# A change to a kernel

A Trainium2 kernel in raw Bass. Each change is traced through the code before it is run; then its result is given, and at the end why.

## The inputs

From the reference program:

~~~python
D_MODEL = 2048
BATCH = 1
SEQ = 256
DEPTH = 1
DEC_BATCH = 8
DEC_SEQ = 8
PAST_LEN = 2048
PAGE_SIZE = 128
HEAD_DIM = 128
FOX_HEADS = 8
FOX_WIDTH = FOX_HEADS * HEAD_DIM
NSA_HEADS = 8
NSA_KV_GROUPS = 2
HEADS_PER_GROUP = NSA_HEADS // NSA_KV_GROUPS
NSA_WIDTH = NSA_HEADS * HEAD_DIM
KV_WIDTH = NSA_KV_GROUPS * HEAD_DIM
N_NSA_BRANCHES = 3
N_MIXERS = 2
CMP_BLOCK = 32
CMP_STRIDE = 16
SEL_BLOCK = 64
N_SELECT = 16
N_LOCAL_SEL = 2
WINDOW = 512
N_GROUPS = 4
EXPERTS_PER_GROUP = 8
N_EXPERTS = N_GROUPS * EXPERTS_PER_GROUP
TOP_K_IN_GROUP = 2
D_FF_EXPERT = 256
ROPE_THETA = 10000.0
NORM_EPS = 1e-6
Q_BLOCK = 128
SEL_Q_BLOCK = 32
POOL_NUM = 5
POOL_DEN = 4
NEG_INF = -1e30
FORCE_SCORE = 1e9
IN_SIZES = (FOX_WIDTH, FOX_WIDTH, FOX_WIDTH, FOX_HEADS, NSA_WIDTH, KV_WIDTH, KV_WIDTH, KV_WIDTH, KV_WIDTH, KV_WIDTH, KV_WIDTH, NSA_HEADS * N_NSA_BRANCHES, N_MIXERS * D_MODEL)
IN_COLS = sum(IN_SIZES)
kernel_name = 'fox_nsa_gated_hybrid_hier_moe_step'
F32 = jnp.float32
~~~

The reference program's inputs, by name, type and shape:

~~~text
x_prompt: float32 [1, 256, 2048]
x_sample: float32 [8, 8, 2048]
cache_fox_k: float32 [1, 160, 128, 8, 128]
cache_fox_v: float32 [1, 160, 128, 8, 128]
cache_fox_logf: float32 [1, 160, 128, 8]
cache_cmp_k: float32 [1, 160, 128, 2, 128]
cache_cmp_v: float32 [1, 160, 128, 2, 128]
cache_slc_k: float32 [1, 160, 128, 2, 128]
cache_slc_v: float32 [1, 160, 128, 2, 128]
cache_win_k: float32 [1, 8, 512, 2, 128]
cache_win_v: float32 [1, 8, 512, 2, 128]
page_table: int32 [8, 16]
norm_mix: float32 [1, 2048]
w_in: float32 [1, 2048, 9760]
fox_f_bias: float32 [1, 8]
fox_q_norm: float32 [1, 128]
fox_k_norm: float32 [1, 128]
nsa_q_norm: float32 [1, 128]
nsa_k_norm: float32 [1, 128]
cmp_pos_k: float32 [1, 32, 128]
cmp_w1_k: float32 [1, 4096, 128]
cmp_w2_k: float32 [1, 128, 128]
cmp_pos_v: float32 [1, 32, 128]
cmp_w1_v: float32 [1, 4096, 128]
cmp_w2_v: float32 [1, 128, 128]
nsa_gate_bias: float32 [1, 24]
w_up_fox: float32 [1, 1024, 2048]
w_up_nsa: float32 [1, 1024, 2048]
w_out: float32 [1, 2048, 2048]
norm_ffn: float32 [1, 2048]
w_router_group: float32 [1, 2048, 4]
b_router_group: float32 [1, 4]
w_router_expert: float32 [1, 2048, 32]
b_router_expert: float32 [1, 32]
w_gate_e: float32 [1, 32, 2048, 256]
w_up_e: float32 [1, 32, 2048, 256]
w_down_e: float32 [1, 32, 256, 2048]
~~~

## The kernel

This version passes the check below. Parts that the changes do not touch are left out, as marked.

~~~python
from contextlib import ExitStack
import numpy as np
import concourse.bass as bass
from concourse import mybir
FP32 = mybir.dt.float32
I32 = mybir.dt.int32
ALU = mybir.AluOpType
ACT = mybir.ActivationFunctionType
AX = mybir.AxisListType
P = 128
DM = 2048
KD = DM // P
TP, NB, NT = 256, 8, 8
TS = NB * NT
T = TP + TS
FH, G, R = 8, 2, 4
H = G * R
PAGES, PAST = 16, 2048
NPHYS = 160
WIN = 512
CBLK, CSTR, SELB, NSEL = 32, 16, 64, 16
NC_S = (PAST + NT - CBLK) // CSTR + 1
NC_P = (TP - CBLK) // CSTR + 1
# ... lines 24 to 37 left out
C_LAYOUT = [("ident", P), ("ones", P), ("rot", P), ("tri", P), ("pageoff", P), ("cos", T), ("sin", T),
            ("causal", 384), ("cmpmask", 2 * NC_P), ("cmpvis", 2 * NC_P),
            ("newtri", TS), ("ofseq", TS), ("cover", NSB), ("before", NSB * NSB),
            ("blockof", PAGES * P), ("row_of", P), ("row_win", P), ("row_new", NT), ("row_rep", 32)]
C_AT = {}
# ... lines 43 to 48 left out
P_LAYOUT = [("norm_mix", KD), ("norm_ffn", KD), ("gain", NQK), ("smallbias", 1), ("pos_k", CBLK), ("pos_v", CBLK),
            ("w2_k", P), ("w2_v", P)]
P_AT = {}
_at = 0
for _name, _n in P_LAYOUT:
    P_AT[_name] = (_at, _n)
    _at += _n
P_COLS = _at
class Chain:
    def __init__(self, eng, sem):
        self.eng, self.sem, self.n = eng, sem, 0
    def __call__(self, ins):
        ins.then_inc(self.sem, 1)
        self.n = self.n + 1
        self.eng.wait_ge(self.sem, self.n)
# ... lines 64 to 67 left out
class Pieces:
    def __init__(self, region):
        self.region, self.at = region, 0
    def __call__(self, *shape):
        n = int(np.prod(shape[1:]))
        assert self.at + n <= self.region.shape[1], "the region is full"
        ap = self.region[0:shape[0], self.at:self.at + n]
        self.at += n
# ... lines 76 to 80 left out
class Mem:
    def __init__(self, nc, ctx, mixer):
        def keep(name, *shape, dt=FP32):
            return ctx.enter_context(nc.sbuf_tensor(name, list(shape), dt))
        def sb(name, *shape, dt=FP32):
            return mixer.enter_context(nc.sbuf_tensor(name, list(shape), dt))
        def sem(name):
            return ctx.enter_context(nc.semaphore(name))
        self.cst = keep("cst", P, C_KEEP)
        self.par = keep("par", P, P_COLS)
# ... lines 91 to 107 left out
        self.selmask_all = sb("selmask", P, PAGES * P)
        self.blockof = self.selmask_all[0:NSB, :]
        self.ncum = sb("ncum", P, NB, PAGES, FH)
        self.posc = sb("posc", P, 2)
# ... lines 112 to 122 left out
        self.rows_in = sem("decode_rows_in")
# ... lines 124 to 130 left out
        self.pages = sb("pages", 1, NB * PAGES, dt=I32)
# ... lines 132 to 134 left out
        self.w1_again = (a[:, extra:extra + CBLK * P],
# ... lines 136 to 141 left out
        self.c_in, self.lf_in = sem("c_in"), sem("lf_in")
        self.gw_in = [sem(f"gw_in{s}") for s in range(3)]
        self.bank = ctx.enter_context(nc.psum_tensor("bank", [P, 8, 512], FP32))
        self.small_in = sem("small_in")
# ... lines 146 to 149 left out
    def c(self, name, rows=P):
        at, n = C_AT[name]
        return self.cst[0:rows, at:at + n]
    def p(self, name):
        at, n = P_AT[name]
        return self.par[:, at:at + n]
def compress_stage(nc, m, a):
    with ExitStack() as ctx:
        def sem(name):
            return ctx.enter_context(nc.semaphore(name))
        NU = NB
        HALF = CBLK // 2
        rows = [x[:, 0:8192].rearrange("p (c i e n) -> p c i e n", c=2 * PAGES, i=HALF, e=2)
                for x in (m.flat, m.zt[:, :, :].rearrange("p j t -> p (j t)"))]
        vtf = m.vt[:, :, :, :].rearrange("p a b c -> p (a b c)")
        ahead = vtf[:, 0:HALF * 256].rearrange("p (i c n) -> p i c n", i=HALF, c=2 * PAGES)
        room = Pieces(m.selmask_all)
        hid, low = room(P, 2, 512), room(P, 256)
# ... lines 168 to 173 stand in the diff
        pos_done, pre_done, ahead_read = sem("pos_done"), sem("pre_done"), sem("ahead_read")
        act_ready, out_done, out_kept = sem("act_ready"), sem("out_done"), sem("out_kept")
        dve_step, sum_ready, w_sum_ready, diff_ready = (
            sem("dve_step"), sem("sum_ready"), sem("w_sum_ready"), sem("diff_ready"))
        sqx_ready, norm_done, rs_ready = sem("sqx_ready"), sem("norm_done"), sem("rs_ready")
# ... lines 179 to 187 stand in the diff
                    eng.wait_ge(pre_done, u - 1)
                eng.dma_start(rows[u % 2][:, e * PAGES + pg, :, :, :].rearrange("p i e n -> p (i e n)"),
                              a["cmp_kv"][bass.ds(v, 1), kv, :, :].rearrange("o p n -> (o p) n")
                              ).then_inc(rows_in[u % 2], 16)
        @block.sync
        def _(sp):
            sp.dma_start(m.pages[:, :], a["pages"]).then_inc(m.small_in, 16)
            sp.dma_start(m.cst[:, :], a["consts"][:, 0:C_KEEP]).then_inc(m.small_in, 16)
            sp.dma_start(m.par[:, :], a["params"]).then_inc(m.small_in, 16)
            sp.dma_start(m.wring[:, 0:2, :].rearrange("p s n -> p (s n)"), a["w1_k"]).then_inc(m.w1_in[0], 16)
            sp.wait_ge(m.small_in, 48)
            load(sp, 0, 0)
            sp.dma_start(m.wring[:, 2:4, :].rearrange("p s n -> p (s n)"), a["w1_v"]).then_inc(m.w1_in[1], 16)
            load(sp, 1, 0)
            for c in range(4):
                sp.dma_start(m.ut[:, 4 * c:4 * c + 4, :], a["x_t"][:, 4 * c:4 * c + 4, :]).then_inc(m.small_in, 16)
            for u in range(2, NU):
                load(sp, u, 0)
# ... lines 206 to 224 stand in the diff
                    nc.tensor.matmul(m.bank[:, 4, :], m.p("w2_k"), hid[:, 0, :], start=True, stop=True).then_inc(out_done, 1)
                else:
                    for e in range(2):
                        for g in range(G):
                            at = (2 * g + e) * P
                            last = nc.tensor.matmul(m.bank[0:NC_S, 5, (2 * e + g) * P:(2 * e + g + 1) * P],
                                                    hid[:, 1, at:at + NC_S], m.p("w2_v"), start=True, stop=True)
                    last.then_inc(out_done, 1)
            def chain(out, w, src):
                for l in range(HALF):
                    last = nc.tensor.matmul(out, w[:, l, :], src[l], start=(l == 0), stop=(l == HALF - 1))
                return last
            position(0)
# ... lines 238 to 244 stand in the diff
                if u == 0:
                    position(1)
                if u >= 2:
                    second(u - 2)
# ... lines 249 to 254 stand in the diff
                if u - 1 in NORM_AT:
                    r = NORM_AT[u - 1]
                    pe.wait_ge(sqx_ready, r + 1)
                    for k in range(4):
# ... lines 259 to 262 left out
            second(NU - 1)
        @block.scalar
        def _(act):
            act.wait_ge(m.small_in, 48)
            load(act, 0, 1)
# ... lines 268 to 279 stand in the diff
                    r = NORM_AT[u]
                    act.wait_ge(m.small_in, 112)
                    if r >= 2:
                        act.wait_ge(norm_done, r - 1)
                    nc.scalar.activation(sqx[r % 2], m.ut[:, 4 * r:4 * r + 4, :], ACT.Square).then_inc(sqx_ready, 1)
                if u == 6:
                    act.wait_ge(norm_done, 4)
                    act.wait_ge(w_sum_ready, 2)
                    nc.scalar.activation(rs, m.bank[:, 7, 0:T], ACT.Sqrt, bias=m.eps[:, :], scale=1.0 / DM
                                         ).then_inc(rs_ready, 1)
        @block.vector
        def _(dve):
            step = Chain(dve, dve_step)
            def weights(kv):
                dve.wait_ge(m.w1_in[kv], 16)
                nc.vector.tensor_tensor(w_sum[kv], w1[kv][:, 0:HALF, :], w1[kv][:, HALF:CBLK, :], ALU.add
# ... lines 296 to 302 stand in the diff
                odd = r[:, :, :, 1, :].rearrange("p c i (g j) -> p c i g j", g=G)
                even = r[:, :, :, 0, :].rearrange("p c i (g j) -> p c i g j", g=G)
                for g in range(G):
                    nc.vector.tensor_tensor(out[:, :, :, g, 0:3], even[:, :, :, g, 1:4], odd[:, :, :, g, 0:3], ALU.subtract)
                for e in range(2):
                    c = slice(e * PAGES, e * PAGES + PAGES - 1)
                    nxt = slice(e * PAGES + 1, e * PAGES + PAGES)
# ... lines 310 to 314 left out
            def sums(u):
# ... lines 316 to 320 left out
                out = hid[:, s, :].rearrange("p (g c j e) -> p c g j e", g=G, c=2 * PAGES, e=2)
                mine = low.rearrange("p (c g j) -> p c g j", c=2 * PAGES, g=G)
                for e, part in ((0, m.bank[:, s, 256:512]), (1, m.bank[:, 2 + s, 0:256])):
                    last = nc.vector.tensor_tensor(out[:, :, :, :, e], part.rearrange("p (c g j) -> p c g j", c=2 * PAGES, g=G),
                                                   mine, ALU.add)
                last.then_inc(sum_ready, 1)
            def keep(u):
                pair, kv = u // 2, u % 2
                dve.wait_ge(out_done, u + 1)
                if kv == 0:
# ... lines 331 to 339 left out
            for u in range(NU):
# ... lines 341 to 347 left out
                if u == 7:
                    dve.wait_ge(rs_ready, 1)
                    nc.vector.reciprocal(rs, rs).then_inc(rs_ready, 1)
                    dve.wait_ge(rs_ready, 2)
                    for k in range(KD):
                        nc.vector.scalar_tensor_tensor(out=m.ut[:, k, :], in0=m.ut[:, k, :],
                                                       scalar=m.p("norm_mix")[:, k:k + 1], in1=rs, op0=ALU.mult, op1=ALU.mult)
# ... lines 355 to 357 left out
def project_stage(nc, m, a):
    with ExitStack() as ctx:
        def sem(name):
            return ctx.enter_context(nc.semaphore(name))
# ... lines 362 to 368 left out
        w1 = [[w1k[:, l * P:(l + 1) * P] for l in range(CBLK)],
              [w1v0[:, l * P:(l + 1) * P] if l < 20 else w1v1[:, (l - 20) * P:(l - 19) * P] for l in range(CBLK)]]
# ... lines 371 to 387 left out
        block = ctx.enter_context(nc.Block())
        @block.sync
        def _(sp):
            for s in range(2, SLOTS):
                sp.dma_start(m.wring[:, s, :], a["w_proj"][s, :, :]).then_inc(m.w_in[s], 16)
            sp.dma_start(wsmall, a["w_small"].rearrange("p (k c) -> p k c", k=KD)).then_inc(csw_in, 16)
            at = C_AT["cos"][0]
            sp.dma_start(cs, a["consts"][:, at:at + 2 * T].rearrange("p (a t) -> p a t", a=2)).then_inc(csw_in, 16)
            def rings(first, end):
                with sp.Fori(first, end) as i:
                    for s in range(SLOTS):
                        sp.wait_ge(z_done, i * SLOTS + s - SLOTS + 1)
                        sp.dma_start(m.wring[:, s, :], a["w_proj"][bass.ds(i * SLOTS + s, 1), :, :].rearrange(
                            "o p n -> (o p) n")).then_inc(m.w_in[s], 16)
            rings(1, 4)
            sp.wait_ge(small_done, 1)
            sp.dma_start(w1k, a["w1_k"]).then_inc(m.w1_in[0], 16)
            sp.dma_start(w1v0, a["w1_v"][:, 0:20 * P]).then_inc(m.w1_in[1], 16)
            sp.dma_start(w1v1, a["w1_v"][:, 20 * P:CBLK * P]).then_inc(m.w1_in[1], 16)
            rings(4, 6)
            extra0, extra1 = C_AT["causal"][0], C_AT["blockof"][0]
            sp.dma_start(m.cc, a["consts"][:, extra0:extra1]).then_inc(m.c_in, 16)
            rings(6, NW // SLOTS)
            sp.wait_ge(small_ready, 2)
            sp.dma_start(a["logf"], m.small[0:FH, :]).then_inc(m.stores, 16)
            for s in range(3):
                sp.wait_ge(z_done, NW - SLOTS + s + 1)
                sp.dma_start(m.wring[:, s, :], a["w_gate"][s, :, :]).then_inc(m.gw_in[s], 16)
# ... lines 416 to 425 stand in the diff
                               ).then_inc(m.lf_in, 16)
        @block.tensor
        def _(pe):
            def product(n, s):
                pe.wait_ge(m.w_in[s], n * 4 - 4 * s + 16 * (base[s] + 1) if not isinstance(n, int)
# ... lines 431 to 437 left out
            for n in range(NW + 1):
# ... lines 439 to 446 left out
                if n == NQK + 1:
                    pe.wait_ge(small_ready, 2)
                    for t in range(2):
                        nc.tensor.transpose(m.bank[:, 7, t * 24:(t + 1) * 24], m.small[32:56, t * P:(t + 1) * P],
                                            m.c("ident")[32:56, 32:56]).then_inc(gate_tr, 1)
                    for c in range(3):
                        pe.wait_ge(gate_kept, c + 1)
                        for h in range(8):
                            row = 32 + c * 8 + h
                            last = nc.tensor.matmul(m.bank[:, 7, h * TS:(h + 1) * TS],
                                                    m.c("ident")[32:56, row:row + 1].broadcast_to([24, P]),
# ... lines 458 to 477 left out
                if n == PRE_AT:
# ... lines 479 to 483 left out
                    for kv in range(2):
                        src = (m.ckt, m.cvt)[kv]
                        for s in range(8):
                            for c in range(4):
                                l = 8 * c + s
                                at = l % CSTR * 2 * CSTR + l // CSTR
                                w = 32 if l < CBLK - 1 else CW
                                last = nc.tensor.matmul(m.bank[32 * c:32 * c + w, 7, kv * P:(kv + 1) * P],
                                                        src[:, at:at + w], w1[kv][l], start=(s == 0), stop=(s == 7))
                    last.then_inc(pre_pe, 1)
                if n == HSUM_AT:
                    pe.wait_ge(pre_act, PART_READY)
                    for kv in range(2):
                        for c in range(4):
                            last = nc.tensor.matmul(m.bank[:, 7, 256 + 32 * kv:256 + 32 * kv + CW],
                                                    m.part[:, kv * P:(kv + 1) * P], m.c("ident")[:, 32 * c:32 * c + CW],
# ... lines 500 to 508 left out
                if n > NQK:
# ... lines 510 to 513 left out
                    for t in range(3):
                        w = P if t < 2 else TS
                        last = nc.tensor.transpose(m.bank[0:w, 6, t * P:(t + 1) * P], vf[:, v % 2, t * P:t * P + w],
                                                   m.c("ident"))
                    last.then_inc(vtr_done, 1)
        @block.scalar
        def _(act):
            def keep(n, s, out):
                act.wait_ge(z_done, n + 1)
                return nc.scalar.activation(out, m.bank[:, 2 + s % 2, 0:T], ACT.Copy)
            for n in range(NW):
# ... lines 525 to 532 left out
                if n == HSUM_AT:
                    act.wait_ge(pre_pe, PRE_DONE)
                    nc.scalar.activation(m.part, m.bank[:, 7, 0:256], ACT.Copy).then_inc(pre_act, 1)
                if n == GELU_AT:
                    act.wait_ge(pre_pe, HSUM_DONE)
                    for kv in range(2):
                        last = nc.scalar.activation(m.hidp[:, kv, :], m.bank[:, 7, 256 + 32 * kv:256 + 32 * kv + CW],
                                                    ACT.Gelu_apprx_tanh, bias=m.posc[:, kv:kv + 1])
# ... lines 541 to 551 left out
                else:
# ... lines 553 to 555 left out
                    if CV <= v < CV + G:
                        act.wait_ge(z_done, n + 1)
                        nc.scalar.activation(by_offset(m.cvt, v - CV),
                                             m.bank[:, 2 + n % 2, 0:TP].rearrange("p (j l) -> p l j", l=CSTR), ACT.Copy
# ... lines 560 to 569 left out
        @block.vector
        def _(dve):
# ... lines 572 to 635 left out
def prompt_stage(nc, m, a):
    with ExitStack() as ctx:
        def sem(name):
            return ctx.enter_context(nc.semaphore(name))
# ... lines 640 to 646 left out
        def c(name, rows=P):
            at, n = C_AT[name]
            return cc[0:rows, at - extra0:at - extra0 + n]
# ... lines 650 to 666 left out
        c_in, lf_in = m.c_in, m.lf_in
        pe_s, ds, acs = sem("tensor_step"), sem("vector_step"), sem("scalar_step")
# ... lines 669 to 671 left out
        ident, ones = m.c("ident"), m.c("ones")
# ... lines 673 to 679 left out
        block = ctx.enter_context(nc.Block())
        @block.sync
        def _(sp):
            for dst, name in ((m.row_of, "row_of"), (m.row_win, "row_win"), (m.row_new, "row_new"), (m.row_rep, "row_rep")):
                at, n = C_AT[name]
                sp.dma_start(dst, a["consts"][0:dst.shape[0], at:at + n]).then_inc(m.rows_in, 16)
# ... lines 686 to 700 left out
            for i in range(4):
                number = sp.value_load(m.pages[0:1, i:i + 1], min_val=0, max_val=NPHYS - 1)
                sp.dma_start(m.ring[0][:, i, :], a["kv_k"][bass.ds(number, 1), :, :].rearrange("o p n -> (o p) n")
# ... lines 704 to 711 left out
        @block.tensor
        def _(pe):
# ... lines 714 to 729 left out
            pe.wait_ge(m.small_in, 48)
            for t in range(3):
                w = P if t < 2 else TS
                last = nc.tensor.transpose(m.bank[0:w, 0, t * FH:(t + 1) * FH], m.small[0:FH, t * P:t * P + w],
                                           ident[0:FH, 0:FH])
            done(last)
            pe.wait_ge(ds, V_QSAMPLE)
# ... lines 737 to 742 left out
            pe.wait_ge(ds, V_LFTOK)
# ... lines 744 to 747 left out
            pe.wait_ge(ds, V_PROBS)
            for t in range(4):
                last = nc.tensor.transpose(m.bank[0:NC_S, 0, t * P:(t + 1) * P], pcs[:, t, :], ident)
            done(last)
            fill(FILL["pct"])
            pe.wait_ge(ds, V_PCT)
# ... lines 754 to 759 left out
            pe.wait_ge(ds, V_SEL)
            done(nc.tensor.transpose(m.bank[0:NSB, 2, 0:P], rank, ident))
# ... lines 762 to 765 left out
            pe.wait_ge(ds, V_PAGESUM)
# ... lines 767 to 769 left out
            for h in range(FH):
                if h < 2:
                    pe.wait_ge(ds, V_NCN)
                else:
                    pe.wait_ge(acs, h - 1)
                done(nc.tensor.transpose(m.bank[:, (4, 0)[h % 2], 0:P], lf_v[:, :, h], ident))
                fill(FILL["past"][h])
                pe.wait_ge(acs, h + 1)
                if h >= 2:
                    pe.wait_ge(ds, V_PAST + h - 2)
# ... lines 780 to 782 left out
            pe.wait_ge(ds, V_PAST + FH - 1)
            for u in range(NU + 2):
                fill(FILL["unit"][3 * u])
                if u < NU:
# ... lines 787 to 795 left out
                    else:
                        k = m.zt[:, {"fox": FK + h, "slc": SK + h // R, "win": WK + h // R}[kind], :]
                        for t in range(2):
# ... lines 799 to 801 left out
                            if kind == "fox":
                                last = nc.tensor.matmul(out, ident[0:FH, h:h + 1].broadcast_to([FH, P]),
# ... lines 804 to 806 left out
                if 1 <= u <= NU:
# ... lines 808 to 812 left out
                    if kind == "cmp":
                        for t in range(2):
                            last = nc.tensor.transpose(m.bank[0:NC_P, 2 + v % 2, t * P:(t + 1) * P],
                                                       sm[:, v % 2, t * NC_P:(t + 1) * NC_P], ident)
                    else:
                        for t in range(3):
                            last = nc.tensor.transpose(m.bank[:, 2 + v % 2, t * P:(t + 1) * P],
                                                       sm[:, v % 2, (0, P, 2 * P)[t]:(0, P, 2 * P)[t] + P], ident)
# ... lines 821 to 848 left out
        @block.scalar
        def _(act):
            act.wait_ge(ds, V_SHIFT)
            nc.scalar.activation(pcs, pcs, ACT.Exp, scale=SCALE).then_inc(exp_done, 1)
            kept = 0
            def keep(upto):
                nonlocal kept
                while kept < upto:
# ... lines 857 to 859 left out
                    nc.scalar.activation(raw[:, kept % 2, :], m.bank[:, 6 + kept % 2, 0:T], ACT.Copy).then_inc(g_kept, 1)
                    kept += 1
            for h in range(FH):
# ... lines 863 to 866 left out
                nc.scalar.activation(lft[:, h % 2, :], m.bank[:, (4, 0)[h % 2], 0:P], ACT.Copy).then_inc(acs, 1)
            for u in range(NU + 2):
# ... lines 869 to 879 left out
                if 1 <= u <= NU:
# ... lines 881 to 885 left out
                    rows, w = (NC_P, TP) if kind == "cmp" else (P, 384)
                    nc.scalar.activation(pt[0:rows, v % 2, 0:w], m.bank[0:rows, 2 + v % 2, 0:w], ACT.Copy
                                         ).then_inc(pt_ready, 1)
                if u >= 2:
                    v = u - 2
                    kind, h = units[v]
                    if kind in ("fox", "win"):
                        act.wait_ge(pv_done, v + 1)
                        dst = m.zt[:, FQ + h, 0:TP] if kind == "fox" else m.onsa[:, h, 0:TP]
                        nc.scalar.activation(dst, m.bank[:, 4 if kind == "fox" else 5, 0:TP], ACT.Copy
                                             ).then_inc(o_kept, 1)
            keep(NP)
        @block.vector
        def _(dve):
            step = Chain(dve, ds)
# ... lines 901 to 928 left out
            step(nc.vector.tensor_tensor(pair[1], pair[1], c("before"), ALU.mult))
# ... lines 930 to 939 left out
            step(last)
            dve.wait_ge(pe_s, E_CMPO)
            gbv = m.gb[:, :, :].rearrange("p (h n) (b t) -> p h n b t", n=3, t=NT)
            onv = m.onsa[:, :, TP:T].rearrange("p h (b t) -> p h b t", t=NT)
            cmo = m.bank[:, 3, :].rearrange("p (b h t) -> p h b t", b=NB, t=NT)
# ... lines 945 to 951 stand in the diff
            dve.wait_ge(pe_s, E_CUMN)
            step(nc.vector.tensor_scalar(m.ncn, m.bank[0:FH, 2, P:P + TS], -1.0, None, ALU.mult))
            for h in range(FH):
                dve.wait_ge(pe_s, E_PAST + 2 * h + 1)
                step(nc.vector.tensor_scalar(m.ncum[:, :, :, h], m.bank[:, (5, 1)[h % 2], 0:P].rearrange(
# ... lines 957 to 999 left out
def decode_stage(nc, m, a):
    with ExitStack() as ctx:
        def sem(name):
            return ctx.enter_context(nc.semaphore(name))
# ... lines 1004 to 1007 left out
        pt, ptw, ptn = in_arena(P, PAGES, P), in_arena(P, 4, P), in_arena(P, 2, P)
        wk = m.flat[:, 8192 + 4 * PW:KVS * 1024].rearrange("p (q n) -> p q n", q=4)
        wv, qp = in_wring(P, 4, G * P), in_wring(P, 2, 4 * 96)
        pm, pw, pn = in_vt(P, PAGES * P), in_vt(P, 512), in_vt(P, 2, TS)
# ... lines 1012 to 1014 left out
        ident = m.c("ident")
# ... lines 1016 to 1022 left out
        block = ctx.enter_context(nc.Block())
        @block.sync
        def _(sp):
            def load_set(b, kv, q):
                n = 8 * b + 4 * (kv == "v") + q
                if n >= SETS:
                    sp.wait_ge(set_used, n - SETS + 1)
                for i in range(4):
                    at = b * PAGES + 4 * q + i
                    number = sp.value_load(m.pages[0:1, at:at + 1], min_val=0, max_val=NPHYS - 1)
                    sp.dma_start(ring[n % SETS][:, i, :], a["kv_" + kv][bass.ds(number, 1), :, :].rearrange(
# ... lines 1034 to 1046 left out
            at = C_AT["blockof"][0]
            sp.dma_start(m.blockof, a["consts"][0:NSB, at:at + PAGES * P]).then_inc(m.rows_in, 16)
# ... lines 1049 to 1071 left out
        @block.tensor
        def _(pe):
            for b in range(NB):
                last = nc.tensor.transpose(m.bank[:, b // 4, (b % 4) * P:(b % 4 + 1) * P],
                                           m.ncum[:, b, :, :].rearrange("p g h -> p (g h)"), ident)
# ... lines 1077 to 1090 left out
            def rows(j, n=32):
                return slice(32 * j, 32 * j + n)
            def scores(b, q):
# ... lines 1094 to 1098 left out
                for e in range(3):
                    for j in range(4):
                        h = 2 * j + e if e < 2 else FH + j // 2
                        nc.tensor.matmul(m.bank[rows(j), q, :], qp[:, b % 2, 96 * j + 32 * e:96 * j + 32 * e + 32],
                                         k[:, :, h * P:(h + 1) * P], start=(e == 0), stop=False)
                for i in range(4):
                    for j in range(4):
                        at = ((4 * q + i) * FH + 2 * j) * NT
                        nc.tensor.matmul(m.bank[rows(j, 16), q, i * P:(i + 1) * P], spread[:, at:at + 16],
                                         m.ncum[:, b, :, :].rearrange("p g h -> p (g h)"), start=False, stop=False)
                if b == 0 and q == 0:
                    pe.wait_ge(m.rows_in, 80)
                for j in range(4):
                    last = nc.tensor.matmul(m.bank[rows(j), q, :], m.maskq[:, b, j, :], m.blockof[:, q * 512:(q + 1) * 512],
                                            start=False, stop=True)
                last.then_inc(set_used, 1)
            def new_scores(b):
# ... lines 1116 to 1118 left out
                for e in range(3):
                    for j in range(4):
                        kt = FK + 2 * j + e if e < 2 else SK + j // 2
                        nc.tensor.matmul(m.bank[rows(j), 4, 0:NT], qp[:, b % 2, 96 * j + 32 * e:96 * j + 32 * e + 32],
                                         m.zt[:, kt, cols], start=(e == 0), stop=False)
                for j in range(4):
                    nc.tensor.matmul(m.bank[rows(j, 16), 4, 0:NT], spread[0:FH, 16 * j:16 * j + 16],
                                     m.ncn[:, b * NT:(b + 1) * NT], start=False, stop=False)
                for j in range(4):
                    nc.tensor.matmul(m.bank[rows(j), 4, 0:NT], m.row_rep, m.row_new, start=False, stop=True)
                for j in range(4):
                    nc.tensor.matmul(m.bank[rows(j), 4, NT:2 * NT], qp[:, b % 2, 96 * j + 64:96 * j + 96],
                                     m.zt[:, WK + j // 2, cols], start=True, stop=False)
                for j in range(4):
                    last = nc.tensor.matmul(m.bank[rows(j), 4, NT:2 * NT], m.row_rep, m.row_new, start=False, stop=True)
                last.then_inc(new_done, 1)
            def win_scores(b):
                pe.wait_ge(win_in, 32 * (b + 1))
                for j in range(4):
                    nc.tensor.matmul(m.bank[rows(j), 5, :], qp[:, b % 2, 96 * j + 64:96 * j + 96],
                                     wk[:, :, (j // 2) * P:(j // 2 + 1) * P], start=True, stop=False)
                for j in range(4):
                    last = nc.tensor.matmul(m.bank[rows(j), 5, 0:P], m.row_rep, m.row_win, start=False, stop=True)
# ... lines 1142 to 1152 left out
            def turn(b):
                for q in range(4):
                    pe.wait_ge(exp_done, 8 * b + q + 1)
                    for i in range(4):
                        last = nc.tensor.transpose(m.bank[:, q, i * P:(i + 1) * P],
                                                   pm[:, (4 * q + i) * P:(4 * q + i + 1) * P], ident)
                    last.then_inc(tr_done, 1)
                pe.wait_ge(exp_done, 8 * b + 8)
                for x in range(2):
                    last = nc.tensor.transpose(m.bank[0:TS, 4, (x + 1) * P:(x + 2) * P], pn[:, x, :], ident)
                last.then_inc(tr_done, 1)
                for i in range(4):
                    last = nc.tensor.transpose(m.bank[:, 5, i * P:(i + 1) * P], pw[:, i * P:(i + 1) * P], ident)
                last.then_inc(tr_done, 1)
            def values(b):
                if b:
                    pe.wait_ge(out_kept, b)
                for pg in range(PAGES):
                    q = pg // 4
                    n = 8 * b + 4 + q
                    if pg % 4 == 0:
                        pe.wait_ge(set_in[n % SETS], 64 * (n // SETS + 1))
                        pe.wait_ge(pt_ready, 4 * b + q + 1)
                    v = ring[n % SETS][:, pg % 4, :]
                    for j in range(4):
                        nc.tensor.matmul(m.bank[rows(j), 6, 0:2 * P], pt[:, pg, rows(j)], v[:, 256 * j:256 * j + 256],
                                         start=(pg == 0), stop=False)
                    for j in range(4):
                        at = (FH + j // 2) * P
                        last = nc.tensor.matmul(m.bank[rows(j), 6, 2 * P:3 * P], pt[:, pg, rows(j)], v[:, at:at + P],
                                                start=False, stop=False)
                    if pg % 4 == 3:
# ... lines 1185 to 1188 left out
                for j in range(4):
                    nc.tensor.matmul(m.bank[rows(j), 6, 0:2 * P], ptn[0:TS, 0, rows(j)],
                                     m.vt[0:TS, 2, FV + 2 * j:FV + 2 * j + 2, :].rearrange("p h d -> p (h d)"),
                                     start=False, stop=False)
                for j in range(4):
                    nc.tensor.matmul(m.bank[rows(j), 6, 2 * P:3 * P], ptn[0:TS, 0, rows(j)], m.vt[0:TS, 2, SV + j // 2, :],
                                     start=False, stop=False)
                for i in range(4):
                    for j in range(4):
                        g = j // 2
                        nc.tensor.matmul(m.bank[rows(j), 6, 3 * P:4 * P], ptw[:, i, rows(j)], wv[:, i, g * P:(g + 1) * P],
                                         start=False, stop=False)
                for j in range(4):
                    last = nc.tensor.matmul(m.bank[rows(j), 6, 3 * P:4 * P], ptn[0:TS, 1, rows(j)],
# ... lines 1203 to 1221 left out
        def _(act):
            for b in range(NB):
                act.wait_ge(nm_ready, b + 1)
                for q in range(4):
                    nc.scalar.activation(pm[:, q * 512:(q + 1) * 512], m.bank[:, q, :], ACT.Exp, bias=nm[:, 0:1],
                                         accum_out=ls[:, q:q + 1]).then_inc(exp_done, 1)
                act.wait_ge(pn_clear, b + 1)
                nc.scalar.activation(pn[:, 0, b * NT:(b + 1) * NT], m.bank[:, 4, 0:NT], ACT.Exp, bias=nm[:, 0:1],
                                     accum_out=ls[:, 4:5]).then_inc(exp_done, 1)
                nc.scalar.activation(pn[:, 1, b * NT:(b + 1) * NT], m.bank[:, 4, NT:2 * NT], ACT.Exp, bias=nm[:, 1:2],
                                     accum_out=ls[:, 5:6]).then_inc(exp_done, 1)
                nc.scalar.activation(pw, m.bank[:, 5, :], ACT.Exp, bias=nm[:, 1:2], accum_out=ls[:, 6:7]
                                     ).then_inc(exp_done, 2)
                act.wait_ge(tr_done, 6 * b + 5)
                nc.scalar.activation(ptn[0:TS, :, :], m.bank[0:TS, 4, P:3 * P].rearrange("p (x n) -> p x n", x=2), ACT.Copy
                                     ).then_inc(ptw_ready, 1)
                act.wait_ge(tr_done, 6 * b + 6)
                nc.scalar.activation(ptw, m.bank[:, 5, :].rearrange("p (i n) -> p i n", i=4), ACT.Copy
                                     ).then_inc(ptw_ready, 1)
                act.wait_ge(pv_done, b + 1)
                nc.scalar.activation(osb, m.bank[:, 6, :], ACT.Copy).then_inc(o_ready, 1)
        @block.vector
        def _(dve):
# ... lines 1245 to 1281 left out
            nc.vector.tensor_copy(spread.rearrange("p (n t) -> p n t", t=NT), bc(ident, NT)).then_inc(cum_ready, 1)
# ... lines 1283 to 1324 left out
def merge_stage(nc, m, a):
    with ExitStack() as ctx:
        pieces = Pieces(m.tail)
        def sem(name):
            return ctx.enter_context(nc.semaphore(name))
# ... lines 1330 to 1342 left out
        block = ctx.enter_context(nc.Block())
        @block.sync
        def _(sp):
            def load_gates(i):
                for s in range(2):
                    sp.wait_ge(m.g_out[s], 16 * GJ * (i + 1))
                sp.dma_start(gates[:, i % 2, :, :], a["gates"][GJ * i:GJ * i + GJ, :, :].rearrange("j p n -> p j n")
                             ).then_inc(g_in[i % 2], 16)
            for i in range(2):
                load_gates(i)
            sp.dma_start(m.flat[:, KD * T:2 * KD * T], a["x_tok"]).then_inc(x_in, 16)
            sp.dma_start(a["slot_token"], a["no_token"]).then_inc(tok_in, 16)
            for n in range(SLOTS, NW):
                sp.wait_ge(tile_done, n - SLOTS + 1)
                sp.dma_start(m.wring[:, n % SLOTS, :], a["w_merge"][n, :, :]).then_inc(m.w_in[n % SLOTS], 16)
                if n in (2 * GJ, 3 * GJ):
                    sp.wait_ge(sig_ready, n - GJ)
                    load_gates(n // GJ)
            sp.wait_ge(tok_in, 16)
        @block.tensor
        def _(pe):
# ... lines 1364 to 1398 left out
        def _(act):
            for j in range(KD):
                act.wait_ge(g_in[j // GJ % 2], 16 * (j // (2 * GJ) + 1))
                if j >= 2:
                    act.wait_ge(mix_ready, j - 1)
                nc.scalar.activation(sg[:, j % 2, :], gates[:, j // GJ % 2, j % GJ, :], ACT.Sigmoid).then_inc(sig_ready, 1)
            for half in range(2):
                for b in range(2):
                    act.wait_ge(h_ready, 5 * half + 2 * b + 2)
                    nc.scalar.activation(junk.rearrange("p (c n) -> p c n", c=2),
                                         h01[:, b, :].rearrange("p (c q n) -> p c q n", c=2, q=2)[:, :, half, :], ACT.Square,
                                         accum_out=m.ss[:, b, half:half + 1]).then_inc(ss_ready, 1)
                    act.wait_ge(ss_ready, 3 * half + b + 1)
                act.wait_ge(h_ready, 5 * half + 5)
                nc.scalar.activation(junk[:, 0:512], h2[:, half, :], ACT.Square,
                                     accum_out=m.ss[:, 2, half:half + 1]).then_inc(ss_ready, 1)
                act.wait_ge(ss_ready, 3 * half + 3)
        @block.vector
        def _(dve):
            for j in range(KD):
                bk = 2 * (j % 2)
                dve.wait_ge(sig_ready, j + 1)
                dve.wait_ge(tile_done, j + 1)
                nc.vector.tensor_tensor(pa, m.bank[:, bk, 0:T], sg[:, j % 2, 0:T], ALU.mult)
                nc.vector.tensor_tensor(pb, m.bank[:, bk + 1, 0:T], sg[:, j % 2, T:2 * T], ALU.mult).then_inc(dve_step, 1)
                dve.wait_ge(dve_step, j + 1)
                nc.vector.tensor_tensor(mix[:, j, :], pa, pb, ALU.add).then_inc(mix_ready, 1)
                dve.wait_ge(mix_ready, j + 1)
            dve.wait_ge(x_in, 16)
            for half in range(2):
                dve.wait_ge(tile_done, KD + 8 * half + 8)
                for b in range(2):
                    for c in range(2):
                        hv = h01[:, b, c * 1024 + half * 512:c * 1024 + (half + 1) * 512]
                        nc.vector.tensor_tensor(hv, hv, m.bank[:, OB[half][2 * b + c], :], ALU.add).then_inc(h_ready, 1)
                hv = h2[:, half, :]
                nc.vector.tensor_tensor(hv, hv, m.bank[:, OB[half][4], :], ALU.add).then_inc(h_ready, 1)
# ... lines 1436 to 1446 left out
E_AT = {}
# ... lines 1448 to 1460 left out
class ExpertMem:
    def __init__(self, nc, ctx, m):
        def sb(name, *shape, dt=FP32):
            return ctx.enter_context(nc.sbuf_tensor(name, list(shape), dt))
        def sem(name):
            return ctx.enter_context(nc.semaphore(name))
# ... lines 1467 to 1484 left out
        at = P_AT["w2_k"][0]
        self.hid = m.par[:, at:at + 256].rearrange("p (s n) -> p s n", s=2)
        self.gu_in = [[sem(f"gu_in{s}_{c}") for c in range(4)] for s in range(2)]
# ... lines 1488 to 1495 left out
def route_stage(nc, m, e, a):
    with ExitStack() as ctx:
        pieces = Pieces(m.tail)
        def sem(name):
            return ctx.enter_context(nc.semaphore(name))
# ... lines 1501 to 1506 left out
        rs = pieces(P, 3)
# ... lines 1508 to 1516 left out
        def c(name, rows=P):
            at, n = E_AT[name]
            return ec[0:rows, at:at + n]
# ... lines 1520 to 1527 left out
        block = ctx.enter_context(nc.Block())
        @block.sync
        def _(sp):
            sp.dma_start(wr[:, :, :], a["w_router"].rearrange("p (k c) -> p k c", k=KD)).then_inc(r_in, 16)
            sp.dma_start(br[:, :], a["b_router"].broadcast_to([P, NG + NE])).then_inc(r_in, 16)
            sp.dma_start(ec[:, :], a["e_consts"]).then_inc(r_in, 16)
            sp.dma_start(e.token_id[:, :], a["token_id"]).then_inc(r_in, 16)
            at, n = E_AT["stack"]
            sp.dma_start(e.stack[:, :], a["e_consts"][:, at:at + n]).then_inc(moved, 16)
            for n in range(2):
                load_base(sp, e, a, n)
        @block.gpsimd
        def _(pool):
            pool.wait_ge(r_in, 64)
            pool.wait_ge(slots_ready, 1)
            for b in range(3):
                rows = P if b < 2 else TS
                for idx in (e.hi_at, e.lo_at):
                    pool.indirect_dma_start(out=a["slot_token"],
                                            out_offset=bass.IndirectOffsetOnAxis(ap=idx[0:rows, b:b + 1], axis=0),
                                            in_=e.token_id[0:rows, b:b + 1], in_offset=None).then_inc(table, 16)
            pool.wait_ge(table, 96)
            pool.dma_start(e.tok_at[:, :], a["slot_token"].rearrange("(g p) o -> p (g o)", p=P),
                           allow_slow_non_contiguous=True).then_inc(table, 16)
            pool.wait_ge(table, 112)
        @block.scalar
        def _(act):
            act.wait_ge(dve_step, 1)
            nc.scalar.activation(rs[:, 0:2], rs[:, 0:2], ACT.Sqrt, bias=m.eps[:, :], scale=1.0 / DM).then_inc(rs_ready, 1)
# ... lines 1557 to 1584 left out
            nc.scalar.activation(lgt[:, T:3 * P], m.bank[0:NG + NE, 5, TP:T], ACT.Copy).then_inc(lgt_ready, 1)
# ... lines 1586 to 1591 left out
        def _(pe):
            for n in range(NTR):
                if n == 4:
                    pe.wait_ge(r_in, 64)
                    pe.wait_ge(dve_step, 1)
                    nc.tensor.matmul(m.bank[:, 0, 0:1], c("fold"), rs[:, 2:3], start=True, stop=True).then_inc(fold_done, 1)
# ... lines 1598 to 1603 left out
                    last = nc.tensor.transpose(m.bank[:, 1 + n % 4, j * P:(j + 1) * P], src, m.c("ident"))
# ... lines 1605 to 1629 left out
        def _(dve):
# ... lines 1631 to 1637 left out
            for n in range(1, NTR, 2):
                if n == 5:
                    dve.wait_ge(fold_done, 1)
                    nc.vector.tensor_copy(rs[:, 2:3], m.bank[:, 0, 0:1]).then_inc(rs_ready, 1)
# ... lines 1642 to 1749 left out
def experts_stage(nc, m, e, a):
    with ExitStack() as ctx:
        def sem(name):
            return ctx.enter_context(nc.semaphore(name))
# ... lines 1754 to 1766 left out
        block = ctx.enter_context(nc.Block())
        @block.sync
        def _(sp):
            def load_gu(n):
                for c in range(4):
                    if c < 3:
                        sp.wait_ge(gu_free, 3 * (n - 2) + c + 1)
                    else:
                        sp.wait_ge(gu_done, AT["base", n - 2] + 1)
                    sp.dma_start(e.wgu[:, n % 2, 4 * c:4 * c + 4, :].rearrange("p k n -> p (k n)"),
                                 a["w_gu"][n * P:(n + 1) * P, c * DM:(c + 1) * DM]).then_inc(e.gu_in[n % 2][c], 16)
            def load_dn(n):
                sp.wait_ge(dn_done, AT["base", n - 2] + 1)
                sp.dma_start(e.wdn[:, n % 2, :, :].rearrange("p f n -> p (f n)"), a["w_dn"][n * P:(n + 1) * P, :]
                             ).then_inc(e.dn_in[n % 2], 16)
            for n in range(2, NE + 2):
                if n < NE:
                    load_gu(n)
                if n >= 4:
                    load_dn(n - 2)
            sp.wait_ge(gu_done, NTILE)
            sp.dma_start(hb, a["h_kept"]).then_inc(last_moved, 16)
            for b in range(3):
                sp.wait_ge(add_step, 2 * b + 2)
                cols = slice(b * DM, (b + 1) * DM if b < 2 else KD * T)
                sp.dma_start(a["y_tok"][:, cols], hb[:, cols]).then_inc(m.stores, 16)
            sp.wait_ge(m.stores, 9 * 16)
        @block.gpsimd
        def _(pool):
# ... lines 1796 to 1837 left out
            for b in range(3):
                for j in range(2):
                    idx = (e.hi_at, e.lo_at)[j][:, b:b + 1] if b < 2 else (e.hi2_at, e.lo2_at)[j][:, :]
                    src = a["y_slot"] if b < 2 else a["y_slot"].rearrange("r (c n) -> (r c) n", c=2)
                    pool.indirect_dma_start(out=got[b][j], out_offset=None, in_=src,
                                            in_offset=bass.IndirectOffsetOnAxis(ap=idx, axis=0)).then_inc(back_in[b], 16)
        @block.tensor
        def _(pe):
# ... lines 1846 to 1919 left out
        def _(act):
            for i in range(NTILE):
                act.wait_ge(gu_done, i + 1)
                if i >= 1:
                    act.wait_ge(st_done, i)
                nc.scalar.activation(e.part, m.bank[:, i % 2, :], ACT.Copy).then_inc(part_ready, 1)
                act.wait_ge(st_done, i + 1)
                if i >= 2:
                    act.wait_ge(hid_ready, i - 1)
                nc.scalar.activation(e.sg[:, i % 2, :], m.bank[:, 4 + i % 2, 0:2 * TW], ACT.Silu
                                     ).then_inc(silu_ready, 1)
            for j in range(NTILE - 2, NTILE):
                act.wait_ge(y_ready, j + 1)
                act.dma_start(a["y_slot"][TILE_OF[j] * TW:(TILE_OF[j] + 1) * TW, :].rearrange(
                    "t (j n) -> j t n", j=4), e.yt[j % NY]).then_inc(last_moved, 16)
        @block.vector
        def _(dve):
# ... lines 1937 to 1991 left out
def shape_constants():
# ... lines 1993 to 2004 left out
    pos = np.concatenate([np.arange(TP), PAST + np.arange(TS) % NT]).astype(np.float32)
# ... lines 2006 to 2056 left out
def kernel(**inputs):
# ... lines 2058 to 2062 left out
    at = np.concatenate([[0], np.cumsum(sizes)])
# ... lines 2064 to 2151 left out
~~~

## The check

Each version is built for the chip and then run in the instruction-level simulator with its race detector on. The run must end, and the outputs must be finite and agree with the reference within bounds. A version can fail by a data race, a semaphore race, a deadlock, NaN or inf, wrong values, a read of memory that it has not written, or a refusal by the build. The simulator fills memory that was never written with NaN and refuses most reads of bytes that still belong to an earlier tile.

## Change 1, to the kernel above

~~~diff
--- before.py
+++ after.py
@@ -168,6 +168,8 @@
         in_onsa = Pieces(m.onsa[:, :, :].rearrange("p h t -> p (h t)"))
         w_sum = [in_onsa(P, HALF, P), m.flat[:, 12288:12288 + HALF * P].rearrange("p (l f) -> p l f", f=P)]
         rs = in_onsa(P, T)
+        pos_part = rs[:, 0:2 * P]
+        POS_READY = 3
         sqx = [m.gb[:, :, :].rearrange("p c t -> p (c t)")[:, 0:4 * T].rearrange("p (k t) -> p k t", k=4),
                m.snew_all[:, 0:4 * T].rearrange("p (k t) -> p k t", k=4)]
         rows_in = [sem(f"rows_in{s}") for s in range(2)]
@@ -179,9 +181,11 @@
         w1 = [m.wring[:, 2 * kv:2 * kv + 2, :].rearrange("p s (l f) -> p (s l) f", f=P) for kv in range(2)]
         NORM_AT = {2 + r: r for r in range(4)}
         block = ctx.enter_context(nc.Block())
+        MINE = 5
+        POOL_IN = 16 * 2 * MINE
         def load(eng, u, e):
             pair, kv = u // 2, u % 2
-            for pg in range(PAGES):
+            for pg in range(PAGES - MINE if u < 2 else PAGES):
                 v = eng.value_load(m.pages[0:1, (2 * pair + e) * PAGES + pg:(2 * pair + e) * PAGES + pg + 1], min_val=0,
                                    max_val=NPHYS - 1)
                 if pg == 0 and u >= 2:
@@ -206,19 +210,42 @@
             sp.wait_ge(pre_done, NU - 1)
             for s in range(2):
                 sp.dma_start(m.wring[:, s, :], a["w_proj"][s, :, :]).then_inc(m.w_in[s], 16)
+        def rows_arrived(eng, u):
+            eng.wait_ge(rows_in[u % 2], 512 * (u // 2 + 1) - POOL_IN)
+            if u < 2:
+                eng.wait_ge(m.lf_in, POOL_IN * (u + 1))
+        @block.gpsimd
+        def _(pool):
+            pool.wait_ge(m.small_in, 48)
+            for u in range(2):
+                for e in range(2):
+                    for pg in range(PAGES - MINE, PAGES):
+                        v = pool.value_load(m.pages[0:1, e * PAGES + pg:e * PAGES + pg + 1], min_val=0, max_val=NPHYS - 1)
+                        pool.dma_start(rows[u][:, e * PAGES + pg, :, :, :].rearrange("p i e n -> p (i e n)"),
+                                       a["cmp_kv"][bass.ds(v, 1), u, :, :].rearrange("o p n -> (o p) n")
+                                       ).then_inc(m.lf_in, 16)
         @block.tensor
         def _(pe):
             pe.wait_ge(m.small_in, 48)
             def position(kv):
                 pe.wait_ge(m.w1_in[kv], 16)
-                pos = m.p(("pos_k", "pos_v")[kv])
-                for l in range(CBLK):
-                    last = nc.tensor.matmul(m.bank[:, 6 + kv, 0:1], w1[kv][:, l, :], pos[:, l:l + 1],
-                                            start=(l == 0), stop=(l == CBLK - 1))
+                at = P_AT[("pos_k", "pos_v")[kv]][0]
+                for i in range(CBLK // 4):
+                    for c in range(4):
+                        l = CBLK // 4 * c + i
+                        last = nc.tensor.matmul(m.bank[32 * c:32 * c + 32, 6 + kv, 0:P], m.par[:, at + l:at + l + 32],
+                                                w1[kv][:, l, :], start=(i == 0), stop=(i == CBLK // 4 - 1))
+                last.then_inc(pos_done, 1)
+            def position_sums():
+                for kv in range(2):
+                    pe.wait_ge(act_ready, kv + 1)
+                    for c in range(4):
+                        last = nc.tensor.matmul(m.bank[:, 6, P + kv:P + kv + 1], pos_part[:, kv * P:(kv + 1) * P],
+                                                m.c("ident")[:, 32 * c:32 * c + 1], start=(c == 0), stop=(c == 3))
                 last.then_inc(pos_done, 1)
             def second(u):
                 pair, kv = u // 2, u % 2
-                pe.wait_ge(act_ready, 2 + u + 1)
+                pe.wait_ge(act_ready, POS_READY + u + 1)
                 if u >= 2:
                     pe.wait_ge(out_kept, u - 1)
                 if kv == 0:
@@ -238,7 +265,7 @@
             for u in range(NU):
                 kv, s = u % 2, u % 2
                 pe.wait_ge(w_sum_ready, kv + 1)
-                pe.wait_ge(rows_in[s], 512 * (u // 2 + 1))
+                rows_arrived(pe, u)
                 if u >= 2:
                     pe.wait_ge(sum_ready, u - 1)
                 chain(m.bank[:, s, 0:256], w_sum[kv], [rows[s][:, :, l, 1, :] for l in range(HALF)])
@@ -249,6 +276,8 @@
                 pe.wait_ge(diff_ready, 2 * u + 1)
                 chain(m.bank[:, 2 + s, 0:256], w1[kv][:, HALF:CBLK, :], [ahead[:, l, :, :] for l in range(HALF)]
                       ).then_inc(ahead_read, 1)
+                if u == 0:
+                    position_sums()
                 pe.wait_ge(diff_ready, 2 * u + 2)
                 chain(m.bank[:, s, 256:512], w1[kv][:, 0:HALF, :], [rows[s][:, :, l, 0, :] for l in range(HALF)]
                       ).then_inc(pre_done, 1)
@@ -268,12 +297,14 @@
             load(act, 1, 1)
             for kv in range(2):
                 act.wait_ge(pos_done, kv + 1)
-                nc.scalar.activation(m.posc[:, kv:kv + 1], m.bank[:, 6 + kv, 0:1], ACT.Copy).then_inc(act_ready, 1)
+                nc.scalar.activation(pos_part[:, kv * P:(kv + 1) * P], m.bank[:, 6 + kv, 0:P], ACT.Copy).then_inc(act_ready, 1)
+            act.wait_ge(pos_done, 3)
+            nc.scalar.activation(m.posc[:, :], m.bank[:, 6, P:P + 2], ACT.Copy).then_inc(act_ready, 1)
             for u in range(NU):
                 if u + 2 < NU:
                     load(act, u + 2, 1)
                 act.wait_ge(sum_ready, u + 1)
-                act.wait_ge(act_ready, 2)
+                act.wait_ge(act_ready, POS_READY)
                 nc.scalar.activation(hid[:, u % 2, :], hid[:, u % 2, :], ACT.Gelu_apprx_tanh,
                                      bias=m.posc[:, u % 2:u % 2 + 1]).then_inc(act_ready, 1)
                 if u in NORM_AT:
@@ -296,7 +327,7 @@
                                         ).then_inc(w_sum_ready, 1)
             def differences(u):
                 r = rows[u % 2]
-                dve.wait_ge(rows_in[u % 2], 512 * (u // 2 + 1))
+                rows_arrived(dve, u)
                 if u:
                     dve.wait_ge(ahead_read, u)
                 out = ahead.rearrange("p i c (g j) -> p c i g j", g=G)
@@ -416,10 +447,10 @@
         @block.gpsimd
         def _(pool):
             pool.dma_start(m.pages_col[:, :], a["pages_col"]).then_inc(m.lf_in, 16)
-            pool.wait_ge(m.lf_in, 16)
+            pool.wait_ge(m.lf_in, 2 * 160 + 16)
             pool.indirect_dma_start(out=m.arow[:, :], out_offset=None, in_=a["logf_pool"],
                                     in_offset=bass.IndirectOffsetOnAxis(ap=m.pages_col[:, :], axis=0)).then_inc(m.lf_in, 16)
-            pool.wait_ge(m.lf_in, 32)
+            pool.wait_ge(m.lf_in, 2 * 160 + 32)
             for name in ("win_k", "win_v"):
                 pool.dma_start(a["o_" + name].rearrange("b (c e) -> b c e", e=1024),
                                a["old_" + name][:, NT * G * P:WIN * G * P].rearrange("b (c e) -> b c e", e=1024)
@@ -945,7 +976,7 @@
             for h in range(H):
                 last = nc.vector.tensor_tensor(onv[:, h, :, :], cmo[:, h, :, :], gbv[:, h, 0, :, :], ALU.mult)
             step(last)
-            dve.wait_ge(lf_in, 32)
+            dve.wait_ge(lf_in, 2 * 160 + 32)
             step(nc.vector.tensor_reduce(psum_pg, arow[:, :].rearrange("p (k h) -> p h k", h=FH), AX.X, ALU.add))
             dve.wait_ge(pe_s, E_CUMP)
             nc.vector.tensor_scalar(ncs[0:FH, :], m.bank[0:FH, 1, 0:TP], -(float(P) ** 0.5), None, ALU.mult)
~~~

### Trace

1. The hunks in diff order.
 - `pos_part = rs[:, 0:2 * P]`, `POS_READY = 3`: a view of a piece of `m.onsa`.
 - `MINE = 5`, `POOL_IN = 160`; `load` issues 11 pages instead of 16 for u < 2.
 - `rows_arrived`: waits on `rows_in[u % 2]` and, for u < 2, on `m.lf_in`. A new gpsimd block issues 20 DMAs into `rows[0]`, `rows[1]`, all incrementing `m.lf_in`.
 - `position`: column-tiled matmuls into banks 6 and 7, columns 0:128. `position_sums`: bank 6, columns 128 and 129.
 - `second`: the `act_ready` base moves from 2 to `POS_READY`.
 - The PE and DVE row waits become `rows_arrived`.
 - `position_sums()` is placed in u == 0.
 - ACT: copies into `pos_part`, then into `m.posc`; the gelu waits for 3.
 - Project and prompt stages: `lf_in` thresholds 16, 32, 32 become 336, 352, 352.

2. `pos_part`. `rs = in_onsa(P, T)` has T = 320 columns and 256 are used. The other writer shown is the Sqrt at u == 6, on ACT. PE reads `pos_part` in `position_sums`, and ACT passes `act.wait_ge(pos_done, 3)` before its unit loop. That orders the read before the Sqrt. Closed. `w_sum[0]` is a separate piece.

3. `rows_in` counts. For u = 0, SP and ACT each issue 11 pages: 2 * 11 * 16 = 352, and the wait is 512 - 160 = 352. For u = 2 the total is 352 + 512 = 864, and the wait is 1024 - 160 = 864. For u = 6 the wait is 2048 - 160 = 1888 = 352 + 3 * 512. Can a later unit's increments meet an earlier wait? Loads of u = 2 are behind `eng.wait_ge(pre_done, u - 1)`, which needs unit 0's last chain, issued after PE's wait. DVE's differences for unit 0 feed that chain through `diff_ready`. Closed.

4. Page coverage. Pool takes pg 11 to 15 for e = 0 and 1. Its index `e * PAGES + pg` equals `load`'s with pair 0, and `cmp_kv` index u equals kv. Destination columns agree. The page numbers are read after `pool.wait_ge(m.small_in, 48)`. SP issues the `x_t` loads, which share that semaphore, only after its own wait for 48, so 48 means exactly the first three DMAs. Closed.

5. `m.lf_in` in this stage. Pool issues for u = 0 ten DMAs, then immediately for u = 1 ten more. No wait stands between the two trips of `for u in range(2)`. All twenty do `.then_inc(m.lf_in, 16)`: 160 from unit 0, 160 from unit 1. Readers do `eng.wait_ge(m.lf_in, POOL_IN * (u + 1))`, that is 160 for unit 0 and 320 for unit 1.
 Question: does 160 imply that unit 0's ten transfers have landed? Suppose nine of unit 0 complete (144) and one of unit 1 completes (16): the value is 160. The wait passes while a page of `rows[0]` is still in flight. Partial counts do the same: each of the 16 SDMA engines posts its own +1.
 Could the common Pool queue order them? The Trainium skill's DMA page says that two DMAs through the same engine and queue are not ordered in completion, that nothing orders DMAs across the 16 engines, and that two in-flight DMAs sharing one semaphore can fill each other's count. It asks for one semaphore per in-flight slot.
 Could another wait cover it? `rows_in[0]` counts only SP and ACT pages. `w_sum_ready` concerns the weights. PE's chain for u = 0 then reads `rows[0][:, :, l, 1, :]` over all 32 page columns, including 11 to 15 and 27 to 31; DVE's `differences(0)` does likewise. Nothing closes it. The wait for 160 can be met by different sets of increments, and the reads behind it lack an order against unit 0's Pool writes.
 For unit 1, 320 is the total of all twenty, so that wait is exact.

6. Later `lf_in` counts. The stage leaves 320. `pages_col` brings 336, and Pool waits for `2 * 160 + 16` = 336. The indirect DMA brings 352, and the wait is 352. The window copies are issued after that wait, so the prompt stage's 352 still names the gather. PE's wait for 320 lies before the next stage's work. Whether an omitted line also waits on `lf_in` is not visible; no claim is made.

7. `position`. For c in 0..3 and i in 0..7, l = 8c + i covers 0 to 31 once. The stationary operand is `m.par[:, at + l:at + l + 32]`. At l = 31 for `pos_v` it ends 63 columns past `at`, inside `w2_k` (128 wide). All of `par` was loaded under `small_in`, so nothing unwritten is read. Output is 32 partitions at 32c by 128 columns. Row 32c holds the wanted sum over eight l; the other rows are finite products of unneeded columns.
 The four groups are interleaved in one bank. Does `start` of c = 1 clear c = 0? The PSUM page gives the zero region as bank by written quadrants, and each c has its own quadrant. The column tiles 0, 32, 64 and 96 are legal. Closed.

8. `position_sums`. out[f] = sum over c of `pos_part[32c, f]`, because the moving column of `ident` is one-hot at 32c. That is the full position sum. kv = 1's `start` clears bank 6 bits, but kv = 0's group in column 128 is finished. ACT's reads of banks 6 and 7 end before `act_ready` 1 and 2, both waited for before the matching matmuls; the bank 7 norm sums come later still. No bank conflict appears.

9. Deadlock and counts. `pos_done` goes 1, 2, 3. ACT issues both first loads, waits 1 and 2, copies, then waits 3. PE reaches `position_sums` after `diff_ready` 1 from DVE, which needs rows but no later ACT result. `act_ready` becomes 3 with posc; gelu u makes it 4 + u, and `second(u)` waits 3 + u + 1 = 4 + u. At u = 7 both are 11. `last.then_inc` stands once in each function. Closed.

10. Weighing. The position rewrite, the `rows_in` arithmetic and the later constants hold. The shared `m.lf_in` does not: increments of unit 1 are in flight when PE and DVE wait for 160 on behalf of unit 0. The ambiguity lies in the semaphore itself and is met at unit 0, before any other risk. The data race on `rows[0]` is its consequence, and wrong values would need a schedule that actually hits it. The forecast is a semaphore race; the remaining doubt is whether the detector treats one Pool queue's completions as ordered.

Verdict before the run: it fails with a semaphore race (chance of passing: 17 in 100).

### Result

The version failed with a semaphore race.

~~~text
SemaphoreRace: PE (I-2183) waits for semaphore $109 lf_in >= 160, which can be met by Pool (I-1857) (incremented it to 16), Pool (I-1871) (incremented it to 32), Pool (I-1885) (incremented it to 48), Pool (I-1899) (incremented it to 64), Pool (I-1913) (incremented it to 80), Pool (I-1927) (incremented it to 96), Pool (I-1941) (incremented it to 112), Pool (I-1955) (incremented it to 128), Pool (I-1969) (incremented it to 144), Pool (I-1983) (incremented it to 160) and also by Pool (I-1955) (incremented it to 128), Pool (I-1969) (incremented it to 144), Pool (I-1983) (incremented it to 160), Pool (I-1999) (incremented it to 176), Pool (I-2015) (incremented it to 192), Pool (I-2031) (incremented it to 208), Pool (I-2047) (incremented it to 224), Pool (I-2063) (incremented it to 240), Pool (I-2079) (incremented it to 256), Pool (I-2095) (incremented it to 272): on hardware the wait may pass
~~~

## Trying a fix

Step 5 found this fault. PE's wait for `lf_in` >= 160 can be met by Pool increments 16 to 160, or by 128 to 272, because unit 1's DMAs share the count in flight. Pool needs a wait for `POOL_IN` before unit 1, ordering its increments after the ten counted.

~~~diff
--- before.py
+++ after.py
@@ -219,4 +219,6 @@
             pool.wait_ge(m.small_in, 48)
             for u in range(2):
+                if u == 1:
+                    pool.wait_ge(m.lf_in, POOL_IN)
                 for e in range(2):
                     for pg in range(PAGES - MINE, PAGES):
~~~

At Pool's new wait only unit 0's ten DMAs have been issued, so 160 is their exact total. Unit 1's increments come after them, which makes the waits of PE and DVE for 160 exact. Totals stay 320, 336 and 352, and no semaphore or memory is added. Pool waits only for its own DMAs, so no cycle arises. The remaining risk is a second fault in the position rewrite or in left-out lines. Chance of passing: 88 in 100.

The patched version passed the check.

The pass confirms that the wait for `POOL_IN` between Pool's two trips removes the reported semaphore race; the patched version was not run on a chip. It cures the fault and keeps the whole change. It gives up the overlap of unit 0's Pool loads with unit 1's. The rewritten `position` passed only together with the rest, so no run proves it alone.

## Why change 1 failed

The Trainium skill's DMA page decides the case: DMAs on one queue are not guaranteed to complete in order, and two in flight on one semaphore can fill each other's count. A chip could be harmed too: the page reports stale reads from this pattern in one test program on trn2.

Before the change Pool loaded no pages here. Each row buffer was counted on its own `rows_in[s]`, with reuse held behind `pre_done`.

The trace in hindsight. Step 5 decided it. The result settles step 10's doubt on whether the detector treats one Pool queue's completions as ordered: for the increments that this wait counts, it does not. Recounted and sound: 352, 864 and 1888 for `rows_in`, 336 and 352 later, `act_ready` 4 + u against 4 + u. One detail of step 2 is false: the Sqrt at u == 6 is not the only other writer of `rs` shown, since DVE's `nc.vector.reciprocal(rs, rs)` at u == 7 writes it too. That write waits for `rs_ready` 1, which the Sqrt raises, so step 2's conclusion stands. Step 6 left open whether an omitted line waits on `lf_in`; the finding does not rest on that. The data race on `rows[0]` named in step 10 has the same root and was not reported; the patched version's added wait removes it.

To carry over. When loads for two buffers share one semaphore and a wait names the first batch's count alone, check that the second batch is not issued before the first batch's full count has been waited for, or that each batch has its own semaphore. A threshold names no particular DMAs when others on its semaphore may be in flight together with the ones it is meant to count.
